# A change to a kernel

A Trainium2 kernel in raw Bass. Each change is traced through the code before it is run; then its result is given, and at the end why.

## The inputs

From the reference program:

~~~python
D_MODEL = 2048
BATCH = 1
SEQ = 256
DEPTH = 1
HEAD_DIM = 128
A_GROUPS = 4
A_WIDTH = A_GROUPS * HEAD_DIM
CHUNK = 128
B_HEADS = 4
DILATED_PAIRS = ((128, 1), (512, 4), (2048, 16))
C_HEADS = 8
C_KV_HEADS = 2
C_GROUP = C_HEADS // C_KV_HEADS
CMP_LEN = 32
CMP_STRIDE = 16
SEL_LEN = 64
SEL_TOP = 16
WIN_LEN = 512
NSA_QBLOCK = 64
BAND_BLOCK = 128
MIX_WIDTH = A_WIDTH + (B_HEADS + C_HEADS) * HEAD_DIM
IN_SPLITS = (2 * A_WIDTH,
             3 * B_HEADS * HEAD_DIM,
             C_HEADS * HEAD_DIM,
             2 * C_KV_HEADS * HEAD_DIM,
             2 * C_KV_HEADS * HEAD_DIM,
             2 * C_KV_HEADS * HEAD_DIM,
             3 * C_HEADS)
IN_WIDTH = sum(IN_SPLITS)
N_MEM = 256
X_HEADS = 4
X_WIDTH = X_HEADS * HEAD_DIM
D_FF = 4 * D_MODEL
EPS = 1e-6
NEG_INF = -1e30
GRID_W = 64
CTX_LEN = 256
N_HEADS = 4
D_KEY = D_MODEL // 2
D_VAL = D_MODEL
HEAD_K = D_KEY // N_HEADS
HEAD_V = D_VAL // N_HEADS
GATE_RANK = 16
GATE_NORM = 16.0
CHUNK_2 = 64
N_MOD = 6
def setup_inputs(seed=0):
    out = dict(first_inputs(seed))
    for name, value in second_inputs(seed + 1).items():
        if name != "x":
            out[name + "_2"] = value
    return out
def setup_inputs(seed=0):
    import zlib
    import numpy as np
    out = dict(_drawn_inputs(seed))
    spreads = {}
    factors = {'norm_mix': 8.0,
     'gmlp_ln_g': 8.0,
     'gmlp_ln_b': 8.0,
     'gmlp_b_s': 8.0,
     'cmp_pos': 22.137,
     'norm_xattn': 8.0,
     'norm_mem': 8.0,
     'norm_mlp': 4.872,
     'final_norm': 2.823,
     'ctx_2': 6.215,
     'c_ctx_2': 8.0,
     'b_ada_2': 5.082,
     'w_decay_up_2': 5.117,
     'b_decay_up_2': 8.0,
     'gla_norm_gain_2': 8.0,
     'pool_scale_2': 6.535,
     'ln_mix_bias_2': 2.759,
     'ln_ffn_bias_2': 2.81}
    for name, (base, spread) in spreads.items():
        noise = np.random.default_rng([zlib.crc32(name.encode()), seed]).standard_normal(out[name].shape)
        drawn = base * np.exp(spread * noise) if base else spread * noise
        out[name] = jnp.asarray(drawn.astype(out[name].dtype))
    for name, factor in factors.items():
        out[name] = (out[name] * factor).astype(out[name].dtype)
    return out
~~~

## The kernel

This version passes the check below. Parts that the changes do not touch are left out, as marked.

~~~python
from contextlib import ExitStack
import numpy as np
import concourse.bass as bass
from concourse import mybir
F32 = mybir.dt.float32
F32R = mybir.dt.float32r
U32 = mybir.dt.uint32
ALU = mybir.AluOpType
ACT = mybir.ActivationFunctionType
AX = mybir.AxisListType.X
P = 128
S = 256
D = 2048
KT = D // P
CH = 2048
# ... lines 16 to 20 left out
NW, NR = 4, 2
# ... lines 22 to 41 left out
NCG = _at
CP = {"mean": (0, 2048), "group": (2048, 4096)}
NCP = 4096
class Queue:
    def __init__(self, engine, sem):
        self.engine, self.sem, self.n, self.seen = engine, sem, 0, {}
    def wait(self, waits):
# ... lines 49 to 53 left out
        for key, (sem, value) in most.items():
            self.seen[key] = value
            self.engine.wait_ge(sem, value)
    def __call__(self, make, *waits, mark=True):
# ... lines 58 to 62 left out
        ins.then_inc(self.sem, 1)
        return (self.sem, self.n)
    def dma(self, out, in_, load, *waits):
        self.wait(waits)
        load.n += 16
        self.engine.dma_start(out, in_).then_inc(load.sem, 16)
        return (load.sem, load.n)
# ... lines 70 to 75 left out
class Load:
    def __init__(self, sem):
        self.sem, self.n = sem, 0
    def all(self):
        return (self.sem, self.n)
class Place:
    def __init__(self, ap):
        self.ap, self.free = ap, []
class Ring:
    def __init__(self, places):
        self.places, self.i = places, 0
    def next(self):
        self.i += 1
        return self.places[(self.i - 1) % len(self.places)]
def program(nc, io, order):
    st = ExitStack()
    found = []
    with st:
        def sem(name):
            return st.enter_context(nc.semaphore(name))
        def sb(name, width, dt=F32):
            return st.enter_context(nc.sbuf_tensor(name, [P, width], dt))
        PE, DV, AC, PO, SP = (Queue(e, sem(n)) for e, n in (
            (nc.tensor, "s_pe"), (nc.vector, "s_dve"), (nc.scalar, "s_act"), (nc.gpsimd, "s_pool"), (nc.sync, "s_sp")))
        everyone = (PE, DV, AC, PO)
        def now():
            return [(q.sem, q.n) for q in everyone if q.n]
        RW = sb("RW", NW * CH)
        RH = sb("RH", NR * CH, F32R)
        RL = sb("RL", NR * CH, F32R)
        X = sb("X", KT * S)
        AH = sb("AH", KT * S, F32R)
        AL = sb("AL", KT * S, F32R)
        C = sb("C", 256 + NPAR)
        MODT = sb("MODT", 96 + 32)
# ... lines 111 to 113 left out
        HH = over.enter_context(nc.sbuf_tensor("HH", [P, 24 * S], F32R))
        HL = over.enter_context(nc.sbuf_tensor("HL", [P, 24 * S], F32R))
        over.close()
        NE = 10048
        G = sb("G", 48 * S + NE)
        E0 = 48 * S
        banks = [Place(st.enter_context(nc.psum_tensor(f"b{i}", [P, 512], F32))) for i in range(8)]
        pairs = Ring([Place((banks[0], banks[1])), Place((banks[2], banks[3]))])
        misc = Ring(banks[4:8])
# ... lines 123 to 127 left out
        ident, ones = C[:, 0:128], C[:, 128:256]
        def par(name, i=None):
            a, b = PAR[name]
            return C[:, 256 + a:256 + b] if i is None else C[:, 256 + a + i:256 + a + i + 1]
        def mod(i, kt):
            return MODT[:, 16 * i + kt:16 * i + kt + 1]
        def cmod(i, kt):
            return MODT[:, 96 + 16 * i + kt:96 + 16 * i + kt + 1]
        w_sems = [Load(sem(f"s_w{i}")) for i in range(NW)]
        loaded, ready_at, prepared = {}, {}, [0]
# ... lines 138 to 143 stand in the diff
                return
            name, i = order[j]
            k = j % NW
            SP.dma(RW[:, k * CH:(k + 1) * CH], io["w_" + name][i], w_sems[k], waits)
            loaded[j] = w_sems[k].all()
        def prepare():
            j = prepared[0]
# ... lines 151 to 159 stand in the diff
                s = n % NR
                split_of[j] = n
                free = gem_used[n - NR] if n >= NR else None
                hi, lo = RH[:, s * CH:(s + 1) * CH], RL[:, s * CH:(s + 1) * CH]
                h = AC(lambda e: e.activation(hi, w, ACT.Copy), loaded[j], free)
                lo_t = DV(lambda e: e.tensor_tensor(lo, w, hi.bitcast(F32), ALU.subtract), h, free)
# ... lines 166 to 171 stand in the diff
            if order is None:
                return 0, None, None
            assert order[j] == (name, i), (order[j], name, i)
            while j not in ready_at:
                prepare()
            n, h, lo_t = ready_at[j]
            while prepared[0] < len(order) and (order[prepared[0]][0] in side or state["gemm"] < n + NR):
                if order[prepared[0]][0] in PLAIN or (order[prepared[0]][0] not in side and state["gemm"] - NR >= len(gem_used)):
                    break
                prepare()
            return n % NR, h, lo_t
        def take_side(name, i):
# ... lines 184 to 194 stand in the diff
            for b in range(n_blocks):
                pair = pairs.next()
                bb = pair.ap
                for c in range(kc):
                    s, wh_t, wl_t = take(name, (first + b) * kc + c)
                    wh = RH[:, s * CH:(s + 1) * CH].rearrange("p (k n) -> p k n", k=4)
                    wl = RL[:, s * CH:(s + 1) * CH].rearrange("p (k n) -> p k n", k=4)
                    PE.wait([wh_t, wl_t, ready[c], bb[0].free, bb[1].free])
                    t = None
                    if form == "T":
# ... lines 205 to 243 left out
        def ap_of(t, base=0):
            return lambda kt: t[:, (base + kt) * S:(base + kt + 1) * S]
        def split(hi, lo, src, *waits, on=None):
            h = AC(lambda e: e.activation(hi, src, ACT.Copy), *waits)
            return (on or DV)(lambda e: e.tensor_tensor(lo, src, hi.bitcast(F32), ALU.subtract), h, *waits)
        class Sums:
            def __init__(self, acc, tmps):
                self.acc, self.tmps, self.n, self.t = acc, tmps, 0, None
            def square(self, x, *waits):
                if self.n == 0:
                    self.t = AC(lambda e: e.activation(self.acc.ap, x, ACT.Square), *waits, self.acc.free)
                else:
                    tm = self.tmps.next()
                    a = AC(lambda e: e.activation(tm.ap, x, ACT.Square), *waits, tm.free)
                    self.t = DV(lambda e: e.tensor_tensor(self.acc.ap, self.acc.ap, tm.ap, ALU.add), a, self.t)
                    tm.free = [self.t]
                self.n += 1
            def plain(self, x, *waits):
                if self.n == 0:
                    self.t = DV(lambda e: e.tensor_copy(self.acc.ap, x), *waits, self.acc.free)
                else:
                    self.t = DV(lambda e: e.tensor_tensor(self.acc.ap, self.acc.ap, x, ALU.add), *waits, self.t)
                self.n += 1
            def over_partitions(self):
                bk = misc.next()
                for k in range(2):
                    t = PE(lambda e: e.matmul(bk.ap[:, 0:256], ones, self.acc.ap[:, k * 256:k * 256 + 256],
                                              start=k == 0, stop=k == 1), self.t, bk.free)
                self.acc.free = [t]
                return bk, t
        def rstd(sums, eps=1e-6):
            bk, t = sums.over_partitions()
            a = DV(lambda e: e.tensor_scalar(RS[:, 256:512], bk.ap[:, 0:256], 1.0 / D, eps, ALU.mult, ALU.add), t, state.get("rs"))
            bk.free = [a]
            b = AC(lambda e: e.activation(RS[:, 512:768], RS[:, 256:512], ACT.Sqrt), a)
            return DV(lambda e: e.reciprocal(RS[:, 0:256], RS[:, 512:768]), b, state.get("rs"))
# ... lines 280 to 283 left out
        def rstd_columns(r):
            bk = misc.next()
            for i in range(2):
                t = PE(lambda e: e.transpose(bk.ap[:, i * 128:i * 128 + 128], RS[:, i * 128:i * 128 + 128], ident), r, bk.free)
            c = DV(lambda e: e.tensor_copy(RC, bk.ap[:, 0:256:128]), t, state.get("rc"))
            bk.free = [c]
            return c
        def feed(src, kt, gain, hi, lo, waits, free):
            for k in (kt, kt + 1):
                d = slice(k * S, k * S + S)
                h = AC(lambda e: e.activation(hi[:, d], src[:, d], ACT.Copy, scale=par(gain, k)), waits, free)
# ... lines 295 to 297 left out
        def load(name, out, in_, waits=()):
            ld = Load(sem("s_l_" + name))
            PO.dma(out, in_, ld, *waits)
            return ld.all()
# ... lines 302 to 307 left out
        dbg_load = Load(sem("s_dbg")) if debug else None
# ... lines 309 to 316 left out
        F0 = E0 + NCA
        SCR = F0
        XK, XV = G[:, F0 + 4096:F0 + 5120], G[:, F0 + 5120:F0 + 6144]
        GN, KC, VC = G[:, F0 + 6144:F0 + 6208], G[:, F0 + 6208:F0 + 6240], G[:, F0 + 6240:F0 + 6496]
        assert F0 + 6496 <= E0 + NE
        bufs = [Place(G[:, SCR + 512 * i:SCR + 512 * i + 512]) for i in range(8)]
        sums = Sums(bufs[0], Ring(bufs[1:3]))
        hA, lA = ap_of(AH), ap_of(AL)
        ra = []
        for c in range(4):
            for kt in (4 * c, 4 * c + 2):
# ... lines 328 to 335 stand in the diff
        got = {}
        def to(dst, key, func=None, free=None):
            def evac(b, bb, t):
                for i in range(2):
                    o = dst[:, b * 1024 + i * 512:b * 1024 + i * 512 + 512]
                    r = DV(lambda e: e.tensor_tensor(pair2(o), pair2(bb[i].ap[:, :]), R2, ALU.mult), t, R, free)
                    bb[i].free = [r]
                    if func is not None:
                        r = AC(lambda e: e.activation(o, o, func), r)
                    got.setdefault(key, []).append(r)
                state["rs"] = [(DV.sem, DV.n)]
            return evac
# ... lines 348 to 356 left out
        def run(*gens):
            gens = list(gens)
            while gens:
                for x in list(gens):
                    if next(x, "end") == "end":
                        gens.remove(x)
        def w_in(*names):
            for name in names:
                if name == "ua":
                    yield from gemm("in", 0, 1, 4, hA, lA, ra, "T", to(UA, "ua", ACT.Gelu_apprx_tanh))
                elif name == "va":
                    yield from gemm("in", 1, 1, 4, hA, lA, ra, "N", to_n(VA, "va", ACT.Gelu_apprx_tanh))
                elif name == "ckv":
                    yield from gemm("in", 2, 1, 4, hA, lA, ra, "T", to(CKV, "ckv"))
                elif name == "qkb":
                    yield from gemm("in", 3, 2, 4, hA, lA, ra, "T", to(QKB, "qkb"))
                elif name == "vb":
                    yield from gemm("in", 5, 1, 4, hA, lA, ra, "N", to_n(VB, "vb"))
                elif name == "qc":
                    yield from gemm("in", 6, 2, 4, hA, lA, ra, "T", to(QC, "qc"))
                elif name == "ksw":
                    yield from gemm("in", 8, 1, 4, hA, lA, ra, "T", to(KSW, "ksw"))
                elif name == "vsw":
                    yield from gemm("in", 9, 1, 4, hA, lA, ra, "N", to_n(VSW, "vsw", free=got["b1free"]))
                elif name == "gates":
                    bk = misc.next()
                    t = small("gates", hA, lA, ra, bk)
                    r = DV(lambda e: e.tensor_tensor(GT[0:32, :], bk.ap[0:32, 0:256], RS[0:32, 0:256], ALU.mult), t, R)
                    bk.free = [r]
                    state["rs"] = [r]
                    r = AC(lambda e: e.activation(GT[0:32, :], GT[0:32, :], ACT.Sigmoid), r)
                    bk = misc.next()
                    for i in range(2):
                        t = PE(lambda e: e.transpose(bk.ap[:, i * 32:i * 32 + 32], GT[0:32, i * 128:i * 128 + 128],
                                                     ident[0:32, 0:32]), r, bk.free)
                    r = DV(lambda e: e.tensor_copy(GN, bk.ap[:, 0:64]), t)
                    bk.free = [r]
                    got["gates"] = [r]
# ... lines 395 to 438 stand in the diff
        for b_ in bufs:
            b_.free = list(base)
        sms = Ring([Place(SM[:, 8 * i:8 * i + 8]) for i in range(8)])
        in_done = []
        def gmlp():
            sm = sms.next()
            W = scr.next()
            w_m = pts.next()
# ... lines 447 to 482 left out
                b = DV(lambda e: e.tensor_tensor(UA[:, j * 512:j * 512 + 512], W.ap, UA[:, j * 512:j * 512 + 512], ALU.mult), a, got["ua"])
# ... lines 484 to 564 left out
        def compress():
            for kv in range(2):
                w_name = ("ck", "cv")[kv]
                hid = misc.next()
                vb = B1.rearrange("p (g n j) -> p g n j", g=2, n=15)
# ... lines 570 to 617 left out
        def nsa():
# ... lines 619 to 656 left out
        in_done = [(PE.sem, PE.n)]
# ... lines 658 to 666 left out
        sums = Sums(scr.next(), Ring([scr.next()]))
# ... lines 668 to 678 left out
        R = rstd(sums)
        RCt = rstd_columns(R)
        hM, lM = ap_of(HH), ap_of(HL)
        got["x"] = []
        def add_x(b, bb, t):
            for i in range(2):
                x = X[:, b * 1024 + i * 512:b * 1024 + i * 512 + 512]
                r = DV(lambda e: e.tensor_tensor(x, bb[i].ap[:, :], x, ALU.add), t, got["x"])
                bb[i].free = [r]
            got["x"] = [r]
        def beside_nsa():
            yield from gemm("outa", 0, 4, 2, hA, lA, [got["mix_ab"]] * 2, "T", add_x)
# ... lines 691 to 697 stand in the diff
                    kt = 4 * b + 2 * i
                    x = X[:, kt * S:kt * S + 512]
                    r = DV(lambda e: e.tensor_tensor(x, bb[i].ap[:, :], x, ALU.add), t, got["x"])
                    bb[i].free = [r]
                    if wait_from[0] <= kt < wait_from[1]:
                        fed.append((kt, r))
                    else:
                        fed.append((kt, feed(X, kt, gain, AH, AL, r, wait_from[2])))
                    sums.square(x, r)
            return evac
        def fed_tiles(fed, wait_from, gain):
            free = [(PE.sem, PE.n)]
            out = [[] for _ in range(4)]
            for kt, r in fed:
                if wait_from[0] <= kt < wait_from[1]:
                    r = feed(X, kt, gain, AH, AL, r, free)
                out[kt // 4].append(r)
            return out
        base = now()
        for b_ in bufs:
            b_.free = list(base)
        sums = Sums(bufs[0], Ring(bufs[1:3]))
        fed, held_back = [], (8, 16, base)
        run(gemm("outb", 0, 4, 2, ap_of(AH, 8), ap_of(AL, 8), [got["mix"]] * 2, "T", add_feed(sums, "norm_xattn", held_back, fed)))
        rx = fed_tiles(fed, held_back, "norm_xattn")
# ... lines 723 to 730 stand in the diff
        def cross():
            held = None
            for h in range(5):
                new = None
                if h < 4:
                    new = scores(XQ[:, h * 256:h * 256 + 256], XK[:, h * 256:h * 256 + 256], None, None, [got["xq"], got["xk"]])
                    yield
                if held is not None:
                    tr = turned(*held, causal=False)
                    o = (h - 1) * S
                    attend([(tr, lambda k, h=h: XV[:, k * 512 + (h - 1) * 128:k * 512 + h * 128], 128)],
                           AH[:, o:o + S], AL[:, o:o + S], got["xv"])
                    yield
                held = new
        run(cross())
# ... lines 746 to 761 stand in the diff
        hid_free = [base] * 24
        hid_ready = [None] * 24
        def up(qn, b0, nb):
            def evac(b, bb, t):
                for i in range(2):
                    kt = (16 * qn + 4 * (b0 + b) + 2 * i) % 24
                    tm = tmps.next()
                    r = DV(lambda e: e.scalar_tensor_tensor(pair2(tm.ap), pair2(bb[i].ap[:, :]), 0.0, R2, ALU.max, ALU.mult), t, R, tm.free)
                    bb[i].free = [r]
                    r2 = AC(lambda e, tm=tm: e.activation(tm.ap, tm.ap, ACT.Square), r)
                    d = slice(kt * S, kt * S + 512)
# ... lines 773 to 775 left out
            yield from gemm("up", 4 * qn + b0, nb, 4, hA, lA, rm, "T", evac)
        def ring24(t, qn):
            return lambda kt: t[:, ((16 * qn + kt) % 24) * S:((16 * qn + kt) % 24 + 1) * S]
        def down(qn):
            ready = [[hid_ready[(16 * qn + 4 * c + k) % 24] for k in range(4)] for c in range(4)]
            yield from gemm("down", 4 * qn, 4, 4, ring24(HH, qn), ring24(HL, qn), ready, "T", add_x)
            for k in range(16):
                hid_free[(16 * qn + k) % 24] = [(PE.sem, PE.n)]
        def mlp():
            yield from up(0, 0, 4)
            for qn in range(3):
# ... lines 787 to 793 stand in the diff
            one.append(DV(lambda e: e.tensor_scalar(MODT[:, a:a + 16], MODT[:, a:a + 16], 1.0, None, ALU.add), got["mod"]))
        base = now()
        l_cg = load("cg", G[:, E0:E0 + NCG], io["c_gla"], [base])
        CTX = G[:, E0 + 5632:E0 + 9728]
        l_ctx = load("ctx", CTX, io["ctx_t"], [base])
        bufs = [Place(G[:, E0 + 2048 + 512 * i:E0 + 2560 + 512 * i]) for i in range(4)]
        for b_ in bufs:
            b_.free = list(base)
        def cg(name):
            a, b = CG[name]
            return G[:, E0 + a:E0 + b]
# ... lines 805 to 816 left out
        sums = Sums(bufs[0], Ring([bufs[1]]))
# ... lines 818 to 828 left out
        rc = [[] for _ in range(4)]
# ... lines 830 to 833 left out
        R = rstd(sums)
        x_ready = []
        for kt in range(16):
# ... lines 837 to 843 left out
        base = now()
        K, Q = G[:, 0:2048], G[:, 2048:4096]
# ... lines 846 to 850 left out
        T0 = E0 + NCG
# ... lines 852 to 864 left out
        for pl in places:
            pl.free = list(base)
        kq = {"k": base, "q": base}
        spill = Load(sem("s_spill"))
# ... lines 869 to 918 left out
        def to_k(dst, key, scale=1.0):
            def evac(b, bb, t):
                for i in range(2):
                    o = dst[:, b * 1024 + i * 512:b * 1024 + i * 512 + 512]
                    r = AC(lambda e: e.activation(o, bb[i].ap[:, :], ACT.Copy, scale=scale), t, kq[key])
                    bb[i].free = [r]
                    got.setdefault(key, []).append(r)
            return evac
        def v_block(h):
            v = Vr.next()
            v.ready = []
            def evac(b, bb, t):
                for i in range(2):
                    o = v.ap[:, i * 512:i * 512 + 512]
                    v.ready.append(AC(lambda e: e.activation(o, bb[i].ap[:, :], ACT.Copy), t, v.free))
                    bb[i].free = [v.ready[-1]]
            return v, gemm("v2", h, 1, 4, hA, lA, rc, "N", evac)
        def ctx_head(h, v, alr_t):
# ... lines 937 to 970 left out
            z = AC.dma(io["state"][h], SS.ap, spill, c)
            SS.free = [z]
            v.free = [t]
        got["k"], got["q"] = [], []
        alr_t = low_rank(rc, None)
        run(gemm("k2", 0, 2, 4, hA, lA, rc, "T", to_k(K, "k")))
# ... lines 977 to 983 stand in the diff
                free, rl = [(PE.sem, PE.n)], [[] for _ in range(4)]
                GB.free = TD.free = list(flat([GB.free, TD.free]))
                for _ in modulate(X, lambda kt: mod(0, kt), lambda kt: mod(1, kt), Ring([ON[0], ON[1]]), x_ready, free, rl):
                    pass
        rc = rl
# ... lines 989 to 998 stand in the diff
        MK = [sb(f"MK{d}", 64, U32) for d in range(2)]
        l_mk = [load(f"mk{d}", MK[d][:, :], io["masks"][d]) for d in range(2)]
        back = Load(sem("s_back"))
        ob = [banks[4], banks[5]]
        misc = Ring([banks[6], banks[7]])
        got["ot"] = [base]
        ot_free = now()
        def lat_head(h, v, zs):
            AC.wait([spill.all(), SS.free])
            lt = AC.dma(SS.ap, io["state"][h], back)
# ... lines 1009 to 1138 left out
        kept = Load(sem("s_kept"))
# ... lines 1140 to 1146 left out
        v, gen = v_block(0)
        run(gen)
        zs = zs0
        for h in range(4):
            nxt, gen = (None, iter(())) if h == 3 else v_block(h + 1)
# ... lines 1152 to 1157 left out
        misc = Ring(banks[4:8])
        base = now()
        def half_tiles(lo_base, hi_base):
            def at(i, n):
                b = (lo_base if i < 8 else hi_base) + (i % 8) * S
                return G[:, b:b + n * S]
            return at
        BG = half_tiles(16 * S, (24 + 16) * S)
        tm2 = Ring([Place(G[:, E0 + 512 * i:E0 + 512 + 512 * i]) for i in range(3)])
        for s in tm2.places:
            s.free = list(base)
        def gate_evac(dst, key):
            def evac(b, bb, t):
                for i in range(2):
                    o = dst(4 * b + 2 * i, 2)
                    r = AC(lambda e, o=o, s=bb[i]: e.activation(o, s.ap[:, :], ACT.Sigmoid), t, base)
                    bb[i].free = [r]
                    got.setdefault(key, []).append(r)
            return evac
        got["y"] = []
        def g_evac(b, bb, t):
            for i in range(2):
                tm = tm2.next()
                a = AC(lambda e, tm=tm, s=bb[i]: e.activation(tm.ap, s.ap[:, :], ACT.Silu), t, tm.free)
                bb[i].free = [a]
                d = slice(b * 1024 + i * 512, b * 1024 + i * 512 + 512)
                m = DV(lambda e, tm=tm, d=d: e.tensor_tensor(tm.ap, tm.ap, OT[:, d], ALU.mult), a, got["ot"])
                z = split(HH[:, d], HL[:, d], tm.ap, m, base)
                tm.free = [z]
                got["y"].append(z)
        l_bg = Load(sem("s_l_bg"))
        AC.wait([kept.all(), base])
        for b in range(4):
            AC.dma(BG(4 * b, 4), io["gate"][b], l_bg)
        got["bg"] = [l_bg.all()]
        run(gemm("g2", 0, 4, 4, hA, lA, rc, "T", g_evac))
        PN = G[:, E0 + 1536:E0 + 1536 + 2048]
        PM = G[:, T0 + 2304:T0 + 4352].rearrange("p (w i t) -> p w i t", w=4, i=2)
        PG = G[:, T0 + 4352:T0 + 6400].rearrange("p (k w n) -> p k w n", k=2, w=4)
        l_cp = load("cp", G[:, T0 + 2304:T0 + 6400], io["c_pool"], [got["y"]])
        def y_evac(b, bb, t):
            for i in range(2):
                o = BG(4 * b + 2 * i, 2)
                r = DV(lambda e, o=o, s=bb[i]: e.tensor_tensor(o, s.ap[:, :], o, ALU.mult), t, got["bg"])
                bb[i].free = [r]
            got["yg"] = [r]
        got["pn"] = []
        def pn_evac(b, bb, t):
            for i in range(2):
                o = PN[:, i * 1024 + b * 512:i * 1024 + b * 512 + 512]
                r = DV(lambda e, o=o, s=bb[i]: e.tensor_copy(o, s.ap[:, :]), t)
                bb[i].free = [r]
                got["pn"].append(r)
        run(gemm("p2", 0, 2, 4, hA, lA, rc, "N", pn_evac))
        run(gemm("gout", 0, 4, 4, ap_of(HH), ap_of(HL), [got["y"]] * 4, "T", y_evac))
        y_done = now()
        BP = half_tiles(8 * S, (24 + 8) * S)
        base = y_done
        got["pp"] = []
        def pool():
            for w in range(4):
                bk = misc.next()
                for k in range(2):
                    for i in range(2):
                        t = PE(lambda e, w=w, k=k, i=i, bk=bk: e.matmul(
                            bk.ap[:, k * 256:k * 256 + 256], PN[:, i * 1024 + (2 * w + k) * 128:i * 1024 + (2 * w + k) * 128 + 128],
                            PM[:, w, i, :], start=i == 0, stop=i == 1), got["pn"], l_cp, bk.free)
                tm = tm2.next()
                a = AC(lambda e, tm=tm, bk=bk: e.activation(tm.ap, bk.ap[:, :], ACT.Copy), t, tm.free)
                bk.free = [a]
                yield
                bk = misc.next()
                for m in range(2):
                    for k in range(2):
                        t = PE(lambda e, w=w, k=k, m=m, bk=bk, tm=tm: e.matmul(
                            bk.ap[:, m * 256:m * 256 + 256], PG[:, k, w, m * 128:m * 128 + 128], tm.ap[:, k * 256:k * 256 + 256],
                            start=k == 0, stop=k == 1), a, bk.free)
                tm.free = [t]
                tm = tm2.next()
                for m in range(2):
                    b = DV(lambda e, m=m, w=w, tm=tm, bk=bk: e.tensor_scalar(tm.ap[:, m * 256:m * 256 + 256], bk.ap[:, m * 256:m * 256 + 256],
                                                                            par("pool_scale", 2 * w + m), None, ALU.mult), t, tm.free)
                bk.free = [b]
                d = slice(w * 512, w * 512 + 512)
                z = split(HH[:, d], HL[:, d], tm.ap, b, y_done)
                tm.free = [z]
                got["pp"].append(z)
                yield
        run(pool(), gemm("bg2", 4, 4, 4, hA, lA, rc, "T", gate_evac(BP, "bp")))
        a_done = now()
        got["m"] = []
        def merge_evac(b, bb, t):
            for i in range(2):
                tm = tm2.next()
                r = DV(lambda e, tm=tm, s=bb[i], o=BP(4 * b + 2 * i, 2): e.tensor_tensor(tm.ap, s.ap[:, :], o, ALU.mult), t, got["bp"], tm.free)
                bb[i].free = [r]
                r = DV(lambda e, tm=tm, o=BG(4 * b + 2 * i, 2): e.tensor_tensor(tm.ap, tm.ap, o, ALU.add), r, got["yg"])
                d = slice(b * 1024 + i * 512, b * 1024 + i * 512 + 512)
                z = split(AH[:, d], AL[:, d], tm.ap, r, a_done)
                tm.free = [z]
                got["m"].append(z)
        run(gemm("pout", 0, 4, 2, ap_of(HH), ap_of(HL), [got["pp"]] * 2, "T", merge_evac))
        def gated_x(which):
            def evac(b, bb, t):
                for i in range(2):
                    for m in range(2):
                        kt = 4 * b + 2 * i + m
                        x = X[:, kt * S:kt * S + S]
                        a = DV(lambda e, x=x: e.tensor_scalar(x, x, ALPHA, None, ALU.mult), got["x"])
                        r = DV(lambda e, x=x, kt=kt, m=m, s=bb[i]: e.scalar_tensor_tensor(
                            x, s.ap[:, m * 256:m * 256 + 256], mod(which, kt), x, ALU.mult, ALU.add), t, a)
                    bb[i].free = [r]
                    sums.plain(X[:, (kt - 1) * S:(kt + 1) * S], r)
                got["xn"] = [r]
            return evac
        bufs = [Place(G[:, E0 + 4608 + 512 * i:E0 + 5120 + 512 * i]) for i in range(6)]
        base = now()
        for b_ in bufs:
            b_.free = list(base)
        sums = Sums(bufs[0], None)
        run(gemm("out2", 0, 4, 4, hA, lA, [got["m"]] * 4, "T", gated_x(2)))
        got["x"] = got["xn"]
        dbg("x5", X[:, :])
        def layer_norm(sums, gain, bias):
# ... lines 1282 to 1301 left out
        md = modulate(X, lambda kt: mod(3, kt), lambda kt: mod(4, kt), tms, x_ready, [(PE.sem, PE.n)], rf)
# ... lines 1303 to 1309 left out
        for s_ in silu_tm.places:
# ... lines 1311 to 1326 left out
        def ffn_down(part):
            a, n = PARTS[part]
            def evac(b, bb, t):
                for i in range(2):
                    for m in range(2):
                        kt = 4 * b + 2 * i + m
                        x = X[:, kt * S:kt * S + S]
                        w = got["x"]
                        if part == 0:
                            w = DV(lambda e, x=x: e.tensor_scalar(x, x, ALPHA, None, ALU.mult), got["x"], rf)
                        r = DV(lambda e, x=x, kt=kt, m=m, s=bb[i]: e.scalar_tensor_tensor(
                            x, s.ap[:, m * 256:m * 256 + 256], mod(5, kt), x, ALU.mult, ALU.add), t, w)
                    bb[i].free = [r]
                    if part == 2:
                        sums.plain(X[:, (kt - 1) * S:(kt + 1) * S], r)
                got["xn"] = [r]
            ready = [[hid_ready[(a + 4 * c + k) % 24] for k in range(4)] for c in range(n // 4)]
            yield from gemm(f"fout{part}", 0, 4, n // 4, lambda kt: HH[:, ((a + kt) % 24) * S:((a + kt) % 24 + 1) * S],
                            lambda kt: HL[:, ((a + kt) % 24) * S:((a + kt) % 24 + 1) * S], ready, "T", evac)
            got["x"] = got["xn"]
            for k in range(n):
                hid_free[(a + k) % 24] = [(PE.sem, PE.n)]
        def ffn():
            yield from ffn_up(0, 8)
            yield from ffn_up(8, 4)
            yield from ffn_down(0)
            yield from ffn_up(12, 4)
            yield from ffn_up(16, 4)
            yield from ffn_down(1)
            yield from ffn_up(20, 2)
            yield from ffn_down(2)
        sums = Sums(bufs[0], None)
        run(ffn())
        dbg("x7", X[:, :])
        o = Load(sem("s_out"))
        for i, t in enumerate(layer_norm(sums, "lnf_g", "lnf_b")):
            if i % 2:
                d = slice(1024 * (i // 2), 1024 * (i // 2) + 1024)
                SP.dma(io["out"][:, d], X[:, d], o, t)
        SP.wait([o.all(), spill.all(), kept.all()])
        if debug:
            PO.wait([dbg_load.all()])
        if order is None:
# ... lines 1370 to 1372 left out
def blocks(w, kt=4, width=512):
# ... lines 1374 to 1379 left out
def columns(v):
# ... lines 1381 to 1383 left out
def constants():
# ... lines 1385 to 1390 left out
    end = np.arange(15) * 16 + 31
# ... lines 1392 to 1414 left out
def layout(a):
# ... lines 1416 to 1428 left out
    ada = a["w_ada_2"][0].reshape(16, P, 6, CH).transpose(2, 0, 1, 3).reshape(96, P, CH)
# ... lines 1430 to 1459 left out
def build(nc, shapes, debug=()):
    dts = {"float32": F32, "uint32": U32}
    io = {n: nc.dram_tensor(f"in_{n}", list(s), dts[d], kind="ExternalInput").ap() for n, (s, d) in shapes.items()}
    io["out"] = nc.dram_tensor("out_0", [P, KT * S], F32, kind="ExternalOutput").ap()
    io["state"] = nc.dram_tensor("state", [4, P, 2048], F32).ap()
    io["gate"] = nc.dram_tensor("gate", [4, P, 1024], F32).ap()
# ... lines 1466 to 1477 left out
    got = r.results[0]["out_0"]
    return np.ascontiguousarray(got.reshape(P, KT, S).transpose(2, 1, 0)).reshape(1, S, D)
~~~

## The check

Each version is built for the chip and then run in the instruction-level simulator with its race detector on. The run must end, and the outputs must be finite and agree with the reference within bounds. A version can fail by a data race, a semaphore race, a deadlock, NaN or inf, wrong values, a read of memory that it has not written, or a refusal by the build. The simulator fills memory that was never written with NaN and refuses most reads of bytes that still belong to an earlier tile.

## Change 1, to the kernel above

~~~diff
--- before.py
+++ after.py
@@ -138,6 +138,7 @@
         gem_used = []
         split_of = {}
         state = {"gemm": 0, "dma": 0}
+        side_todo = []
         side = {}
         def send(j, waits):
             if order is None or j >= len(order):
@@ -151,9 +152,12 @@
             prepared[0] += 1
             name, i = order[j]
             k = j % NW
+            while j not in loaded:
+                step_side()
             w = RW[:, k * CH:(k + 1) * CH]
             if name in side:
-                done = side[name](i, w, loaded[j])
+                side_todo.append((j, side[name](i, w, loaded[j])))
+                return
             else:
                 n = state["gemm"]
                 state["gemm"] += 1
@@ -166,6 +170,12 @@
                 ready_at[j] = (n, h, lo_t)
                 done = lo_t
             send(j + NW, done)
+        def step_side():
+            j, gen = side_todo[0]
+            done = next(gen)
+            if done is not None:
+                side_todo.pop(0)
+                send(j + NW, done)
         def take(name, i):
             j = len(found)
             found.append((name, i))
@@ -184,11 +194,15 @@
             j = len(found)
             found.append((name, i))
             if order is None:
-                side[name](i, RW[:, 0:CH], None)
-                return
+                gen = side[name](i, RW[:, 0:CH], None)
+                return lambda: next(gen)
             assert order[j] == (name, i)
             while prepared[0] <= j:
                 prepare()
+            def piece():
+                if side_todo and side_todo[0][0] <= j:
+                    step_side()
+            return piece
         def used(mark):
             gem_used.append(mark)
         def gemm(name, first, n_blocks, kc, hi, lo, ready, form, evac, dirs=2):
@@ -328,8 +342,7 @@
                 t = feed(X, kt, "norm_mix", AH, AL, [l_x[c], l_c], None)
                 sums.square(X[:, kt * S:kt * S + 512], l_x[c])
             ra.append(t)
-        R = rstd(sums)
-        RCt = rstd_columns(R)
+        R = RCt = None
         UA, VA, QKB, QC = G[:, 0:1024], G[:, 1024:2048], G[:, 2048:4096], G[:, 4096:6144]
         VB, CKV, GT = G[:, 6144:7168], G[:, 7168:8192], G[:, 8192:8448]
         KSW, VSW = G[:, 10240:11264], G[:, 11264:12288]
@@ -395,44 +408,73 @@
         SIL = SM[:, 132:132 + 16], SM[:, 132:132 + 16]
         SILT = sb("SILT", 32)
         sil = AC(lambda e: e.activation(SILT[:, :], C[:, 256 + PAR["c"][0]:256 + PAR["c_ctx"][1]], ACT.Silu), l_c)
-        ada_at = {"acc": [Place(G[:, SCR + 2048:SCR + 4096]), None], "tmp": None, "t": [None, None]}
+        ada_at = {"acc": None, "t": [[None] * 4, [None] * 4]}
         def ada(i, w, ld):
             cb, kt = divmod(i, 16)
             done = []
-            for which in range(2 if cb < 2 else 1):
-                pl = ada_at["acc"][which]
-                a, s_ = pl.ap, SILT[:, which * 16 + kt:which * 16 + kt + 1]
-                if kt == 0:
-                    t = DV(lambda e: e.tensor_scalar(a, w, s_, None, ALU.mult), ld, sil, pl.free)
-                else:
-                    t = DV(lambda e: e.scalar_tensor_tensor(a, w, s_, a, ALU.mult, ALU.add), ld, ada_at["t"][which])
-                ada_at["t"][which] = t
-                done.append(t)
-                if kt == 15:
-                    o = cb * 16 if which == 0 else 96 + cb * 16
-                    for m in range(4):
-                        bk = misc.next()
-                        for j in range(4):
-                            p = PE(lambda e: e.transpose(bk.ap[:, j * 128:j * 128 + 128],
-                                                         a[:, (4 * m + j) * 128:(4 * m + j) * 128 + 128], ident), t, bk.free)
-                        r = DV(lambda e: e.tensor_reduce(MODT[:, o + 4 * m:o + 4 * m + 4],
-                                                         bk.ap[:, :].rearrange("p (j t) -> p j t", j=4), AX, ALU.add), p)
-                        bk.free = [r]
-                    pl.free = [p]
-                    r = DV(lambda e: e.tensor_tensor(MODT[:, o:o + 16], MODT[:, o:o + 16], par("b_ada")[:, cb * 16:cb * 16 + 16], ALU.add), r)
-                    got.setdefault("mod", []).append(r)
-            return done
+            for m in range(4):
+                for which in range(2 if cb < 2 else 1):
+                    pl = ada_at["acc"][which]
+                    d = slice(512 * m, 512 * m + 512)
+                    a, s_ = pl.ap[:, d], SILT[:, which * 16 + kt:which * 16 + kt + 1]
+                    if kt == 0:
+                        t = DV(lambda e: e.tensor_scalar(a, w[:, d], s_, None, ALU.mult), ld, sil, pl.free)
+                    else:
+                        t = DV(lambda e: e.scalar_tensor_tensor(a, w[:, d], s_, a, ALU.mult, ALU.add), ld, ada_at["t"][which][m])
+                    ada_at["t"][which][m] = t
+                    done.append(t)
+                    if kt == 15:
+                        ada_late.append([2, cb, m, which, pl, t])
+                yield done if m == 3 else None
+        def over_rows(cb, m, which, pl, t):
+            bk = misc.next()
+            for j in range(4):
+                p = PE(lambda e: e.transpose(bk.ap[:, j * 128:j * 128 + 128],
+                                             pl.ap[:, (4 * m + j) * 128:(4 * m + j) * 128 + 128], ident), t, bk.free)
+            o = 96 * which + cb * 16 + 4 * m
+            r = DV(lambda e: e.tensor_reduce(MODT[:, o:o + 4], bk.ap[:, :].rearrange("p (j t) -> p j t", j=4), AX, ALU.add), p)
+            bk.free = [r]
+            pl.free = [pl.free, p]
+            r = DV(lambda e: e.tensor_tensor(MODT[:, o:o + 4], MODT[:, o:o + 4],
+                                             par("b_ada")[:, cb * 16 + 4 * m:cb * 16 + 4 * m + 4], ALU.add), r)
+            got.setdefault("mod", []).append(r)
+        ada_late = []
         side["ada"] = ada
+        def late(age=1):
+            for x in ada_late:
+                x[0] -= age
+            while ada_late and ada_late[0][0] <= 0:
+                over_rows(*ada_late.pop(0)[1:])
         def ada_steps(blocks_of_columns, pause):
             due = 0.0
             for cb in blocks_of_columns:
                 for kt in range(16):
-                    due += pause
-                    while due >= 1:
-                        due -= 1
-                        yield
-                    take_side("ada", cb * 16 + kt)
-        run(w_in("ckv", "qkb", "vb", "ua", "va"), ada_steps((2, 3), 0.75))
+                    piece = take_side("ada", cb * 16 + kt)
+                    for _ in range(4):
+                        due += pause / 4
+                        while due >= 1:
+                            due -= 1
+                            yield
+                        late()
+                        piece()
+            for _ in range(2):
+                yield
+                late()
+        def slow(gen, pause):
+            due = 0.0
+            for _ in gen:
+                due += pause
+                while due >= 1:
+                    due -= 1
+                    yield
+        def late_rstd(sums, columns=False):
+            nonlocal R, RCt
+            yield
+            yield
+            R = rstd(sums)
+            if columns:
+                RCt = rstd_columns(R)
+        run(w_in("ckv", "qkb", "vb", "ua", "va"), late_rstd(sums, True))
         scr = Ring(bufs[0:5])
         pts = Ring(bufs[5:8])
         base = now()
@@ -691,7 +733,7 @@
             yield from gemm("xkv", 0, 1, 4, hM, lM, rm, "T", to(XK, "xk"))
             yield from gemm("xkv", 1, 1, 4, hM, lM, rm, "N", to_n(XV, "xv"))
         got["mix"] = []
-        run(nsa(), beside_nsa())
+        run(nsa(), slow(beside_nsa(), 2.4))
         def add_feed(sums, gain, wait_from, fed):
             def evac(b, bb, t):
                 for i in range(2):
@@ -723,8 +765,7 @@
         dbg("x1", X[:, :])
         XQ = G[:, 0:1024]
         got["xq"] = []
-        R = rstd(sums)
-        run(gemm("xq", 0, 1, 4, hA, lA, rx, "T", to(XQ, "xq")))
+        run(gemm("xq", 0, 1, 4, hA, lA, rx, "T", to(XQ, "xq")), late_rstd(sums))
         scr, pts = Ring(bufs[0:4]), Ring(bufs[4:7])
         in_done = [(PE.sem, PE.n)]
         got["mix"] = []
@@ -746,16 +787,16 @@
         base = now()
         for b_ in bufs:
             b_.free = list(base)
-        sums = Sums(bufs[0], Ring(bufs[1:3]))
+        sums = Sums(bufs[7], Ring(bufs[1:3]))
         fed, held_back = [], (0, 4, base)
         run(gemm("xo", 0, 4, 1, hA, lA, [got["mix"]], "T", add_feed(sums, "norm_mlp", held_back, fed)))
         rm = fed_tiles(fed, held_back, "norm_mlp")
-        R = rstd(sums)
         dbg("x2", X[:, :])
         tmps = Ring([Place(G[:, E0 + 4096 + 512 * i:E0 + 4608 + 512 * i]) for i in range(3)])
         base = now()
         for s_ in tmps.places:
             s_.free = list(base)
+        sums_x2 = sums
         ada_at["acc"] = [Place(G[:, E0:E0 + 2048]), Place(G[:, E0 + 2048:E0 + 4096])]
         for s_ in ada_at["acc"]:
             s_.free = list(base)
@@ -787,7 +828,7 @@
                 yield from up(qn + 1, 0, 2)
                 yield from down(qn)
                 yield from up(qn + 1, 2, 2)
-        run(mlp(), ada_steps((0, 1, 4, 5), 1.9))
+        run(mlp(), ada_steps((0, 1, 4), 2.4), late_rstd(sums_x2))
         state["rs"] = [(DV.sem, DV.n)]
         one = []
         for a in (16, 64, 96 + 16):
@@ -977,7 +1018,10 @@
         v, gen = v_block(0)
         run(gen)
         for h in range(4):
-            nxt, gen = (None, iter(())) if h == 3 else v_block(h + 1)
+            if h == 3:
+                nxt, gen = None, gemm("q2", 0, 2, 4, hA, lA, rl, "T", to_k(Q, "q", 1.0 / 16.0))
+            else:
+                nxt, gen = v_block(h + 1)
             run(ctx_head(h, v, alr_t), gen)
             v = nxt
             if h == 2:
@@ -989,10 +1033,9 @@
         alr_t = low_rank(rc, [(PE.sem, PE.n)])
         base = [(PE.sem, PE.n)]
         zs0 = decay(0, 0, alr_t)
-        got["k"], got["q"] = [], []
+        got["k"] = []
         kq["k"] = [kq["used"]]
         run(gemm("k2", 0, 2, 4, hA, lA, rc, "T", to_k(K, "k")))
-        run(gemm("q2", 0, 2, 4, hA, lA, rc, "T", to_k(Q, "q", 1.0 / 16.0)))
         zero = [PO(lambda e: e.memset(pl.ap, 0.0), pl.free) for pl in ATD]
         for pl in ATD:
             pl.free = list(zero)
~~~

### Trace

1. The hunks in order.
 - `side_todo` is added. `prepare` queues a side generator, and `step_side` advances its head and sends `j + NW` when a block ends. The weight slots in RW and the `w_sems` are involved.
 - `take_side` returns a stepping function.
 - The first `rstd` becomes `R = RCt = None`.
 - `ada` becomes a generator of four 512-column pieces. Transposes through `misc` move to `over_rows`, delayed by `ada_late`. `slow` and `late_rstd` are added. The first run loses `ada_steps((2, 3), 0.75)`.
 - `beside_nsa` is slowed by 2.4, and the xq run gets `late_rstd`.
 - The x2 sums move to `bufs[7]`, and their rstd moves into the MLP run.
 - The MLP run has `ada_steps((0, 1, 4), 2.4)` in place of `(0, 1, 4, 5)` at 1.9.
 - `q2` moves into the context loop at h = 3, reading `rl`.

2. Slots. `prepare` of j needs `loaded[j]`, sent by block j-4. For a gemm predecessor, `send(j + NW, done)` is still reached. For a side predecessor, `while j not in loaded: step_side()` drains the queue head in order until that block's fourth piece, where `yield done if m == 3 else None` gives the marks. `done` holds every DVE mark of the block, so the RW slot is refilled only after all of the block's reads. A gemm predecessor was sent at its own prepare, so the queue is non-empty whenever this loop is entered. This closes for slots.

3. Are the accumulators overwritten before `over_rows` reads them? The gemm body is left out. Taking one yield per weight block, the MLP has 64 up and 64 down takes, against 48 * 2.4 = 115 pauses.
 - Number the pieces p, each preceded by floor(0.6(p+1)) yields. The order is G0 a0 G1 G2 a1 G3 G4 a2 G5.
 - First trip: a0 has index 1, and G3 at index 5 is prepared inside the take of G2, after p0, p1 and p2. Piece p3 is forced there, and the later call at p3 finds the head above j and does nothing.
 - Middle trip, block 15 to 16 (the same phase as a0 to a1): m2 is appended at its piece and m3 is forced before the `late()` of p3. The `late()` calls of p3 and p4 bring both to 0, before piece p4 writes kt = 0 of the next column. That write waits for `pl.free`, which includes the transposes.
 - Blocks 31 to 32 (phase a1 to a2): m2 and m3 are forced at G4, and the `late()` calls of p6 and p7 issue them before block 32 is taken.
 - Last trip: after block 47 the two final `yield` / `late()` rounds bring the ages to 0.
 On this pacing the order holds.

4. Operands of the new pieces. `a`, `w[:, d]` and SILT columns are SBUF operands of DVE, starting at partition 0. The reduction reads a PSUM bank into MODT with `p` waited, and `bk.free = [r]` frees the bank. `pl.free = [pl.free, p]` nests lists; `Queue.wait` already receives nested lists such as `[base]`, so the form is in use. For kt > 0, `ada_at["t"][which][m]` orders DVE behind its own previous write, which matters because the Trainium skill's Vector engine page says the pipeline drain does not make a same-engine read-after-write safe.

5. Late R. In the first run, `late_rstd` yields twice and assigns R in its third turn, through `nonlocal`. The first evacuation of a four-chunk gemm comes after four takes, and `to` reads R when called. With one yield per take, R exists by then. For x2 the accumulator is `bufs[7]` at `E0 + NCA + 3584`; `tmps` ends at `E0 + 5632`, so they are disjoint if NCA is at least 2048. NCA is set in left-out lines, so this stays open.

6. `q2` at h = 3. `rl` is bound at h == 2, in the block that modulates X into AH/AL after `run(ctx_head(2...), gen)` has issued `v_block(3)`. `free = [(PE.sem, PE.n)]` covers that gemm's reads, and `rl` supplies the ready marks. `got["q"]` is emptied before the loop and is no longer emptied afterwards, so its marks survive. Whether `ctx_head` touches Q is in left-out lines.

7. Which MODT columns are written? `over_rows` writes `o = 96 * which + cb * 16 + 4 * m`, four at a time. Before the change the printed calls covered 2, 3 and then 0, 1, 4, 5: all six blocks. After it the only printed call is `ada_steps((0, 1, 4), 2.4)`.
 - cb 0 writes columns 0..15 and 96..111; cb 1 writes 16..31 and 112..127; cb 4 writes 64..79.
 - Columns 32..47, 48..63 and 80..95 have no writer.
 Does another change add the missing calls? The hunk offsets run 42 from line 691 to 723, 41 from 746, 41 at 977 and 44 at 989, each explained by the printed hunks, so no hunk that changes the line count is missing before that point, and none is printed after it. A left-out line already computing those blocks would have duplicated them in the passing version.

8. The readers are unchanged: `gated_x(2)` uses `mod(which, kt)`, i.e. MODT columns 32..47, as the pointer scalar of `scalar_tensor_tensor` into X. `modulate` then uses `mod(3, kt)`, columns 48..63, and `ffn_down` uses `mod(5, kt)`, columns 80..95. The `one` loop adds 1.0 to columns 16, 64 and 112 onward only, all written.
 No wait can catch this, because `got["mod"]` holds just the marks that exist. MODT is its own `sb("MODT", 96 + 32)` tensor with no printed memset, so those bytes carry the NaN fill. At kt = 0, `x = bank * NaN + x` is NaN in every element. It runs on through `sums.plain`, the layer norm and the output.

9. Weighing. The stepping protocol and moved rstd hold on the printed pacing; the open points (NCA, Q inside `ctx_head`) rest on unseen lines. The missing column blocks 2, 3 and 5 are certain on every schedule, first met at `gated_x(2)`. The read is of never-written columns of a live tensor that the simulator fills with NaN, so the forecast is a non-finite X and output; a report as an unwritten read is the near alternative.

Verdict before the run: it produces NaN or inf (chance of passing: 4 in 100).

### Result

The version read memory that it had not written, or went out of bounds.

~~~text
RuntimeError: Attempt to read data for sbuf tensor MODT (id: 13) accessed memory that's uninitialized
~~~

## Trying a fix

Step 7 found the fault: of `MODT` (id 13), columns 32..47, 48..63 and 80..95 have no writer. A repair must return blocks 2, 3 and 5 to `ada_steps`; the MLP run has accumulators for them. Closer column blocks also need `ada_late` emptied before each kt = 0 overwrite.

~~~diff
--- before.py
+++ after.py
@@ -412,4 +412,6 @@
         def ada(i, w, ld):
             cb, kt = divmod(i, 16)
+            if kt == 0:
+                late(2)
             done = []
             for m in range(4):
@@ -829,5 +831,5 @@
                 yield from down(qn)
                 yield from up(qn + 1, 2, 2)
-        run(mlp(), ada_steps((0, 1, 4), 2.4), late_rstd(sums_x2))
+        run(mlp(), ada_steps((0, 1, 4, 2, 3, 5), 1.2), late_rstd(sums_x2))
         state["rs"] = [(DV.sem, DV.n)]
         one = []
~~~

All six blocks get a writer, and `one` waits for their marks. The 96 side blocks ask for about 115 pauses, as before, but reach further ahead in `prepare`. `late(2)` issues every pending transpose before kt = 0 overwrites an accumulator, so `pl.free` covers them. The risks are faults that the unwritten read hid: `NCA` below 2048, `Q` used in `ctx_head`, or the nested `pl.free` lists. The patch itself adds no storage. Chance of passing: 80 in 100.

The patched version passed the check.

The passing run bears out that the missing column blocks were the cause, and it shows no fault in the lines kept from the change; it was not run on a chip. The patch cures the fault, since all six column blocks are computed before their readers. It keeps the piecewise stepping but gives up the sparser 2.4 pacing, packing 96 side blocks beside the MLP. `late(2)` was not tested alone, so that run does not prove it necessary.

## Why change 1 failed

The deciding rule, that every block read must be computed first, comes from the check ("a read of memory that it has not written"), and the simulator enforces it. Before the change, the calls with `(2, 3)` and `(0, 1, 4, 5)` together protected the readers. A chip would be harmed too (not run): the gemm results that `gated_x` and `ffn_down` add into X would be scaled by whatever SBUF held there.

The trace in hindsight. Steps 7 and 8 decided it, by listing which sixteen-column blocks `over_rows` writes and which the unchanged readers take. The cause is the real one; the predicted symptom is not. Step 8's "is NaN in every element" and "It runs on through `sums.plain`" and step 9's "a non-finite X and output" are false: the simulator refused the uninitialized read, which step 9 named only as the near alternative.

Step 3's 64 down takes are false for this run: the printed `mlp()` calls `down(qn)` only under `for qn in range(3)`, which is 48. With one yield per take, as that step assumes, the 112 gemm takes end before the 115 pauses do. The ages count `late()` calls and not gemm takes, so its check of the last trip does not depend on that number.

Recounted and holding: 64 up takes, 48 * 2.4 = 115.2, the block boundaries 15 to 16 and 31 to 32, the end `E0 + 5632`, and the hunk offsets 42, 41 and 44.

The gemm pacing in steps 3 and 5, NCA in step 5 and `ctx_head` in step 6 rest on left-out lines. The patched version keeps the moved sums, the late R and the moved `q2`, and its pass shows no fault in them under the check. It does not test step 3's pacing, because it uses 1.2 in place of 2.4 and flushes `ada_late` at kt = 0.

To carry over. When a change moves or trims a list of block indices that a producer loops over, add up the blocks over all its remaining calls and compare them with every index the unchanged readers use. A wait on the list of finished marks does not show that a block is missing.
